# A change to a kernel

A Trainium2 kernel in Tile for eight cores. Each change is traced through the code before it is run; then its result is given, and at the end why.

## The inputs

From the reference program:

~~~python
D_MODEL = 1024
BATCH = 1
SEQ = 1024
DEPTH = 1
N_HEADS = 8
HEAD_DIM = 64
N_KV_HEADS = 2
GROUP = N_HEADS // N_KV_HEADS
ATTN_WIDTH = N_HEADS * HEAD_DIM
KV_WIDTH = 2 * N_KV_HEADS * HEAD_DIM
N_NSA_BRANCHES = 3
CMP_BLOCK = 32
CMP_STRIDE = 16
CMP_HIDDEN = 64
SEL_BLOCK = 64
SEL_TOP_N = 16
WINDOW = 512
Q_BLOCK = 128
POOL_GROUPS = 4
POOL_GROUP_DIM = 128
POOL_WIDTH = POOL_GROUPS * POOL_GROUP_DIM
POOL_WINDOWS = (2, 4, 8, 16)
N_MIXERS = 2
D_FF = 4 * D_MODEL
IN_WIDTH = ATTN_WIDTH + N_NSA_BRANCHES * KV_WIDTH + N_NSA_BRANCHES * N_HEADS + POOL_WIDTH + N_MIXERS * D_MODEL
EPS = 1e-6
NEG = -1e30
FORCE = 1e6
kernel_name = "nsa_pool_gated_hybrid"
_drawn_inputs = setup_float32
def setup_float32(seed: int = 0) -> dict:
    key = jax.random.key(0)
    ks = jax.random.split(key, 16)
    def nrm(k, shape, fan_in):
        return jax.random.normal(k, shape, jnp.float32) * (fan_in ** -0.5)
    def gain(k, shape):
        return 1.0 + 0.02 * jax.random.normal(k, shape, jnp.float32)
    return {
        "x": jax.random.normal(ks[0], (BATCH, SEQ, D_MODEL), jnp.float32),
        "norm1_g": gain(ks[1], (DEPTH, D_MODEL)),
        "w_in": nrm(ks[2], (DEPTH, D_MODEL, IN_WIDTH), D_MODEL),
        "cmp_pe": 0.02 * jax.random.normal(ks[3], (DEPTH, 2, CMP_BLOCK, HEAD_DIM), jnp.float32),
        "cmp_w1": nrm(ks[4], (DEPTH, 2, CMP_BLOCK, HEAD_DIM, CMP_HIDDEN), CMP_BLOCK * HEAD_DIM),
        "cmp_w2": nrm(ks[5], (DEPTH, 2, CMP_HIDDEN, HEAD_DIM), CMP_HIDDEN),
        "w_attn_proj": nrm(ks[6], (DEPTH, ATTN_WIDTH, D_MODEL), ATTN_WIDTH),
        "w_pool": nrm(ks[7], (DEPTH, POOL_GROUPS, POOL_GROUP_DIM, POOL_GROUP_DIM), POOL_GROUP_DIM),
        "pool_scale": gain(ks[8], (DEPTH, POOL_WIDTH)),
        "w_pool_proj": nrm(ks[9], (DEPTH, POOL_WIDTH, D_MODEL), POOL_WIDTH),
        "w_out": nrm(ks[10], (DEPTH, D_MODEL, D_MODEL), D_MODEL),
        "norm2_g": gain(ks[11], (DEPTH, D_MODEL)),
        "w_ff1": nrm(ks[12], (DEPTH, D_MODEL, D_FF), D_MODEL),
        "w_ff2": nrm(ks[13], (DEPTH, D_FF, D_MODEL), D_FF),
        "final_g": gain(ks[14], (D_MODEL,)),
    }
def setup_float32(seed=0):
    import zlib
    import numpy as np
    out = dict(_drawn_inputs(seed))
    spreads = {}
    factors = {'norm1_g': 4.742,
     'cmp_pe': 200.0,
     'pool_scale': 18.338,
     'norm2_g': 13.312,
     'final_g': 23.653}
    for name, (base, spread) in spreads.items():
        noise = np.random.default_rng([zlib.crc32(name.encode()), seed]).standard_normal(out[name].shape)
        drawn = base * np.exp(spread * noise) if base else spread * noise
        out[name] = __import__('jax').numpy.asarray(drawn.astype(out[name].dtype))
    for name, factor in factors.items():
        out[name] = (out[name] * factor).astype(out[name].dtype)
    return out
def setup_inputs():
    return {k: jnp.asarray(v).astype(jnp.bfloat16) for k, v in setup_float32(0).items()}
~~~

## The kernel

This version passes the check below. Parts that the changes do not touch are left out, as marked.

~~~python
from concourse import mybir
import concourse.bass as bass
from concourse.kernels.custom_comms.operand import DstId, remote_transfer
from concourse.libnrt import (
    TRN2_NUM_CORES_PER_NODE as NODE,
    PhysicalAddress,
    get_dma_mask_from_physical,
    logical_to_physical_core_id,
)
BF = mybir.dt.bfloat16
F32 = mybir.dt.float32
ALU = mybir.AluOpType
ACT = mybir.ActivationFunctionType
AX = mybir.AxisListType
ALL = [list(range(8))]
NEGM = -1e30
def input_shard_spec():
    return {"x": (None, ("core_a", "core_b", "hbm"), None)}
def kernel(tc, ins, outs):
    nc = tc.nc
    x_d = ins["x"][0]
    w_in_d = ins["w_in"][0].rearrange("(ko p) c -> p ko c", p=128)
    out_d = outs[0][0]
    from contextlib import ExitStack
    with ExitStack() as es:
        sb = es.enter_context(tc.sbuf_pool(name="sb", bufs=1))
        wp = es.enter_context(tc.sbuf_pool(name="wp", bufs=5))
        pb = es.enter_context(tc.psum_pool(name="pb", bufs=2))
        pm = es.enter_context(tc.psum_pool(name="pm", bufs=2))
        po = es.enter_context(tc.psum_pool(name="po", bufs=1))
        pf = es.enter_context(tc.psum_pool(name="pf", bufs=1))
        e1s = es.enter_context(ExitStack())
        e1 = e1s.enter_context(tc.sbuf_pool(name="e1", bufs=1))
        def big():
            return pb.tile([128, 1024], F32, name="big")
        def mm1(dt=F32):
            if dt == BF:
                return pm.tile([128, 1024], BF, name="mm1")
            return pm.tile([128, 512], F32, name="mm1")
        def one(pool, name, dt=F32):
            return pool.tile([128, 1024 if dt == BF else 512], dt, name=name)
        chain = []
        gate = []
        def sync_dep(inst, on, why):
            tc.add_manual_dep(inst.ins, on.ins.name,
                              mybir.DependencyInfo(mybir.DependencyClass.Sync, mybir.DependencyReason.DATA),
                              reason=why)
        def load(out, in_, depth=2):
            i = nc.sync.dma_start(out=out, in_=in_)
            if len(chain) >= depth:
                sync_dep(i, chain[-depth], "load pacing")
            if gate:
                sync_dep(i, gate.pop(), "exchange first")
            chain.append(i)
            return i
        pool_order = ExitStack()
        pool_order.enter_context(tc.manual_schedule(engines={mybir.EngineType.Pool}))
        zeros = sb.tile([128, 512], BF, name="zeros")
        nc.vector.memset(zeros[:], 0.0)
        warm = sb.tile([128, 1], F32, name="warm")
        nc.scalar.activation(warm[:], zeros[:, 0:1], ACT.Tanh)
        x_sb = sb.tile([128, 1024], BF, name="x_sb")
        nc.sync.dma_start(out=x_sb[:], in_=x_d)
        gv = e1.tile([20, 128], BF, name="gv")
        nc.sync.dma_start(out=gv[0:8, :], in_=ins["norm1_g"][0].rearrange("(a b) -> a b", b=128))
        wa = e1.tile([128, 8, 1304], BF, name="wa")
        for c0, c1 in ((512, 768), (768, 1152), (0, 256), (256, 512), (1152, 1304)):
            load(wa[:, :, c0:c1], w_in_d[:, :, c0:c1], depth=9)
        nc.sync.dma_start(out=gv[8:16, :], in_=ins["norm2_g"][0].rearrange("(a b) -> a b", b=128))
        nc.sync.dma_start(out=gv[16:20, :], in_=ins["pool_scale"][0].rearrange("(a b) -> a b", b=128))
        pe_sb = e1.tile([32, 2, 64], BF, name="pe_sb")
        nc.sync.dma_start(out=pe_sb[:], in_=ins["cmp_pe"][0].rearrange("b l d -> l b d"))
        wpi = sb.tile([128, 8, 512], BF, name="wpi")
# ... lines 74 to 80 stand in the diff
        ident = sb.tile([128, 128], BF, name="ident")
        ones = sb.tile([128, 128], BF, name="ones")
        mhalf = sb.tile([128, 1], F32, name="mhalf")
        nc.gpsimd.memset(mhalf[:], -0.5)
        nc.gpsimd.memset(ones[:], 1.0)
        nc.gpsimd.affine_select(out=ident[:], in_=ones[:], pattern=[[-1, 128]], compare_op=ALU.is_equal,
                                fill=0.0, base=0, channel_multiplier=1)
        gT = sb.tile([128, 20], F32, name="gT")
        t = mm1(BF)
        nc.tensor.transpose(t[:, 0:8], gv[0:8, :], ident[0:8, 0:8])
        nc.vector.tensor_copy(gT[:, 0:8], t[:, 0:8])
        def rms_rstd(src, name, pool):
            sq = pool.tile([128, 1024], BF, name="sq_junk")
            ss = pool.tile([128, 2], F32, name=f"ss_{name}")
            nc.scalar.activation(sq[:, 0:512], src[:, 0:512], ACT.Square, scale=1.0 / 32, accum_out=ss[:, 0:1])
            nc.vector.scalar_tensor_tensor(sq[:, 512:1024], src[:, 512:1024], 1.0 / 1024, src[:, 512:1024],
                                           op0=ALU.mult, op1=ALU.mult, accum_out=ss[:, 1:2])
            r = pool.tile([128, 1], F32, name=f"rs_{name}")
            nc.vector.tensor_scalar(r[:], ss[:, 0:1], ss[:, 1:2], 1e-6, op0=ALU.add, op1=ALU.add)
            nc.gpsimd.tensor_tensor(r[:], r[:], mhalf[:], op=ALU.pow)
            return r
        def norm_T(src, gcol, name, pool, hpool):
            r = rms_rstd(src, name, pool)
            xs = pool.tile([128, 1024], BF, name=f"xs_{name}")
            nc.vector.tensor_scalar(xs[:], src, r[:], None, op0=ALU.mult)
            hT = hpool.tile([128, 8, 128], BF, name=f"hT_{name}")
            ta = mm1(BF)[:, 0:640].rearrange("p (a b) -> p a b", a=5)
            tb = mm1(BF)[:, 0:384].rearrange("p (a b) -> p a b", a=3)
            for k in range(8):
                nc.tensor.transpose(ta[:, k, :] if k < 5 else tb[:, k - 5, :], xs[:, k * 128:(k + 1) * 128], ident[:])
            nc.vector.tensor_tensor(hT[:, 0:5, :], ta, gT[:, gcol:gcol + 5].unsqueeze(2).to_broadcast([128, 5, 128]),
                                    op=ALU.mult)
# ... lines 113 to 119 stand in the diff
        aug = e1.tile([128, 3, 8, 64], BF, name="aug")
        ci = e1.tile([1, 2, 64], F32, name="ci")
        caug = e1.tile([64, 64], BF, name="caug")
        zc = e1.tile([64, 1024], BF, name="zc")
        nc.vector.memset(aug[:], 0.0)
        nc.vector.memset(QK[64:128, :, 0, :], 0.0)
        nc.vector.memset(zc[:], 0.0)
        nc.gpsimd.iota(ii[:, :, 0], pattern=[[128, 8]], base=0, channel_multiplier=0,
                       allow_small_or_imprecise_dtypes=True)
        nc.gpsimd.iota(ii[:, :, 1], pattern=[[0, 8]], base=0, channel_multiplier=1,
                       allow_small_or_imprecise_dtypes=True)
# ... lines 131 to 136 stand in the diff
            nc.gpsimd.memset(aug[:, k, :, 32 + 8 * (k - 1):40 + 8 * (k - 1)], 1.0)
        hT = norm_T(x_sb[:], 0, "n1", e1, sb)
        nc.gpsimd.iota(ci[:, 0, :], pattern=[[128, 8], [0, 8]], base=0, channel_multiplier=0,
                       allow_small_or_imprecise_dtypes=True)
        nc.gpsimd.iota(ci[:, 1, :], pattern=[[0, 8], [16, 8]], base=31, channel_multiplier=0,
# ... lines 142 to 150 stand in the diff
            for k in range(8):
                nc.tensor.matmul(t[:, n * 128:(n + 1) * 128], lhsT=cols(k), rhs=hT[:, k, :],
                                 start=(k == 0), stop=(k == 7))
            return t[:, n * 128:(n + 1) * 128]
# ... lines 155 to 158 left out
        Cc = e1.tile([128, 2, 128], BF, name="Cc")
        for half in range(2):
            t = proj_T(one(po, "ops") if half else one(pf, "fill"), 0, cols(512 + 128 * half))
            for g in range(2):
                put(half, Cc[half * 64:half * 64 + 64, g, :], t[g * 64:g * 64 + 64])
        for g in range(2):
            nc.vector.tensor_copy(Csend[:, 4 * g:4 * g + 4, :], Cc[:, g, :].unsqueeze(1).to_broadcast([128, 4, 128]))
        Kc = e1.tile([64, 2, 2, 128], BF, name="Kc")
        for br in range(2):
            t = proj_T(mm1(), 0, cols(768 + 256 * br))
# ... lines 169 to 175 stand in the diff
            for n in range(2):
                c = a * 256 + n * 128
                proj_T(t, n, cols(c))
            tv = t[:, 0:256].rearrange("p (a b) -> p a b", a=2)
# ... lines 180 to 186 stand in the diff
        for br in range(2):
            t = one(po, "ops") if br else one(pf, "fill")
            c, n = ((896, 128), (1152, 152))[br]
            for k in range(8):
                nc.tensor.matmul(t[:, 0:n], lhsT=hT[:, k, :], rhs=wa[:, k, c:c + n], start=(k == 0), stop=(k == 7))
            if br:
                nc.scalar.activation(gth[:], t[:, 128:152], ACT.Tanh, scale=0.5)
            for g in range(2):
                lastN = put(br, Nsend[:, 4 * g:4 * g + 4, br * 65:br * 65 + 64],
                            t[:, g * 64:(g + 1) * 64].unsqueeze(1).to_broadcast([128, 4, 64]))
# ... lines 197 to 203 stand in the diff
            cc.remote_dma_broadcast_einops(QK[0:64].rearrange("p r a b -> p r (a b)"),
                                           Tsend[:].rearrange("p r a b -> p r (a b)"),
                                           remote_sem=cc.sems[2], rearrange=pat)
            cc.remote_dma_broadcast_einops(N[:], Nsend[:], remote_sem=cc.sems[1], rearrange=pat)
# ... lines 208 to 243 stand in the diff
            for j in range(8):
                nc.tensor.transpose(tv[64:128, j, :], aug[:, k, j, :], ident[:])
            put(k == 2, statq[64:128, :, :] if k == 0 else QK[64:128, :, k, :], tv[64:128])
        cib = e1.tile([1, 2, 64], BF, name="cib")
        nc.vector.tensor_copy(cib[:], ci[:])
        t = one(pf, "fill", BF)
        nc.tensor.transpose(t[:, 0:20], gv[:], ident[0:20, 0:20])
        nc.vector.tensor_copy(gT[:, 8:20], t[:, 8:20])
        peT = sb.tile([128, 32], BF, name="peT")
        t = one(pf, "fill", BF)
        nc.tensor.transpose(t[:, 0:32], pe_sb[:].rearrange("l b d -> l (b d)"), ident[0:32, 0:32])
        nc.vector.tensor_copy(peT[:], t[:, 0:32])
        t = one(po, "ops")
        for k in range(2):
            nc.tensor.matmul(t[0:64, k:k + 1], lhsT=cib[0:1, k, :], rhs=ones[0:1, 0:1], start=True, stop=True)
        nc.vector.tensor_copy(caug[:, 0:2], t[0:64, 0:2])
# ... lines 260 to 288 stand in the diff
            for v in range(2):
                nc.gpsimd.affine_select(out=bm[:, g, v, :], in_=bm[:, g, v, :], pattern=[[1, 128]],
                                        compare_op=ALU.is_ge, fill=0.0, base=0, channel_multiplier=-1)
# ... lines 292 to 309 stand in the diff
            for q in range(4):
# ... lines 311 to 321 stand in the diff
                load(w[:, q * 2:(q + 1) * 2, :], src_fn(q))
            return w
        wo = load_big(lambda q: ins["w_out"][0].rearrange("(ko p) c -> p ko c", p=128)[:, q * 2:q * 2 + 2, :])
        f1v = ins["w_ff1"][0].rearrange("(ko p) c -> p ko c", p=128)
        f2v = ins["w_ff2"][0].rearrange("(j p) c -> p j c", p=128)
        wf1 = [load_big(lambda q, m=m: f1v[:, q * 2:q * 2 + 2, m * 1024:(m + 1) * 1024]) for m in range(4)]
        fg = sb.tile([128, 1024], BF, name="fg")
        load(fg[:], ins["final_g"][:].unsqueeze(0).to_broadcast([128, 1024]))
        wf2 = [wp.tile([128, 8, 1024], BF, name="wbig") for _ in range(4)]
        for h in range(2):
            for m in range(4):
                for q in range(2):
                    load(wf2[m][:, q * 4:q * 4 + 4, h * 512:(h + 1) * 512],
                         f2v[:, m * 8 + q * 4:m * 8 + q * 4 + 4, h * 512:(h + 1) * 512])
        e1s.close()
        e2s = es.enter_context(ExitStack())
        e2 = e2s.enter_context(tc.sbuf_pool(name="e2", bufs=1, reuse_waits="tile"))
# ... lines 339 to 344 stand in the diff
                for b in range(2):
                    p = slice(b * 64, b * 64 + 64)
                    nc.tensor.matmul(t[p, 0:63], lhsT=w1[p, l, :], rhs=Cf[p, l:l + 993:16], start=(l == 0),
                                     stop=(l == 31))
            hx = e2.tile([128, 64], F32, name="hx")
            nc.scalar.activation(hx[:, 0:63], t[:, 0:63], ACT.Identity, bias=peb[:])
            h2_ = e2.tile([128, 64], F32, name="h2_")
            nc.vector.tensor_tensor(h2_[:, 0:63], hx[:, 0:63], hx[:, 0:63], op=ALU.mult)
            nc.vector.tensor_scalar(h2_[:, 0:63], h2_[:, 0:63], 0.044715, 1.0, op0=ALU.mult, op1=ALU.add)
            nc.vector.tensor_tensor(h2_[:, 0:63], h2_[:, 0:63], hx[:, 0:63], op=ALU.mult)
            nc.scalar.activation(h2_[:, 0:63], h2_[:, 0:63], ACT.Tanh, scale=0.7978845608028654)
            nc.vector.scalar_tensor_tensor(hg[:, 0:63], h2_[:, 0:63], 1.0, hx[:, 0:63], op0=ALU.add, op1=ALU.mult)
        def compress_out():
            t = one(po, "ops")
            nc.tensor.matmul(t[0:64, 0:64], lhsT=w2[0:64, :], rhs=hg[0:64, :], start=True, stop=True)
            nc.vector.tensor_scalar(KC[0:64, :], t[0:64, 0:64], 0.5, None, op0=ALU.mult)
            t = one(po, "ops")
            for z in range(2):
                nc.tensor.matmul(t[z * 64:z * 64 + 64, 0:64], lhsT=hg[64:128, :], rhs=w2[64:128, :], start=True,
                                 stop=True)
            nc.vector.tensor_scalar(VC[:, 0:64], t[:, 0:64], 0.5, None, op0=ALU.mult)
        slope = sb.tile([128, 1], F32, name="slope")
        nc.vector.tensor_copy(slope[64:68, :], N[64:68, 0, 133:134])
        nc.vector.tensor_scalar(QK[64:68, :, 0, :], statq[64:68], slope[64:68, :], None, op0=ALU.mult)
# ... lines 369 to 371 left out
        def cmp_attn():
            S = big()
            for i in range(8):
                sl = S[:, i * 64:(i + 1) * 64]
                nc.tensor.matmul(sl, lhsT=QK[0:68, i, 0, :], rhs=KC[0:68, :], start=True, stop=False)
                nc.tensor.matmul(sl, lhsT=cmask[:, i * 128:(i + 1) * 128], rhs=ident[0:64, 0:64], start=False,
                                 stop=True)
            Sv = S[:, 0:512].rearrange("p (a b) -> p a b", a=8)
            mc = e2.tile([128, 8], F32, name="mc")
            nc.vector.tensor_reduce(mc[:], Sv, axis=AX.X, op=ALU.max)
            nc.vector.tensor_scalar(mc[:], mc[:], -1e20, None, op0=ALU.max)
            sc = e2.tile([128, 8, 64], F32, name="sc")
# ... lines 384 to 394 stand in the diff
                nc.tensor.matmul(ob[z][:, i // 2, 0:65], lhsT=PcT[z * 64:z * 64 + 64, i // 2, :],
                                 rhs=VC[z * 64:z * 64 + 64, :], start=True, stop=True)
            rc = e2.tile([128, 8], F32, name="rc")
            for z in range(2):
                nc.vector.tensor_scalar(rc[:, z::2], ob[z][:, :, 64], 1e-30, None, op0=ALU.max)
            nc.vector.reciprocal(rc[:], rc[:])
            nc.vector.tensor_tensor(rc[:], rc[:], N[:, :, 130], op=ALU.mult)
            for z in range(2):
                nc.vector.tensor_tensor(ocw[:, z::2, :], ob[z][:, :, 0:64],
                                        rc[:, z::2].unsqueeze(2).to_broadcast([128, 4, 64]), op=ALU.mult)
        def max_pass(hf):
            for jj in range(2):
                i = hf * 2 + jj
                for br in range(2):
                    k0 = 0 if br == 0 else max(0, i - 4)
                    S = big()
                    n = i + 1 - k0
                    for c0 in range(0, n, 4):
                        cn = min(4, n - c0)
                        last = c0 + cn == n
                        edge = br == 1 and c0 == 0 and i >= 4
                        nc.tensor.matmul(S[:, c0 * 128:(c0 + cn) * 128], lhsT=QK[0:KR, i, 0, :],
                                         rhs=QK[0:KR, k0 + c0:k0 + c0 + cn, 1 + br, :], start=True,
                                         stop=not (last or edge))
                        if last:
                            nc.tensor.matmul(S[:, (n - 1) * 128:n * 128], lhsT=ident[:], rhs=tri[:], start=False,
                                             stop=not edge)
                        if edge:
                            nc.tensor.matmul(S[:, 0:128], lhsT=ident[:], rhs=edg[:], start=False, stop=True)
                    nc.vector.tensor_reduce(mx[hf][:, br, i:i + 1], S[:, 0:n * 128], axis=AX.X, op=ALU.max)
                    yield
            nm = sb.tile([128, 16], BF, name=f"nm{hf}")
            nc.vector.tensor_scalar(nm[:], mx[hf][:].rearrange("p a b -> p (a b)"), -1e20, -1.0, op0=ALU.max,
                                    op1=ALU.mult)
            t = mm1(BF)
            nc.tensor.transpose(t[96:112, 0:128], nm[:], ident[:], tile_position=(0, 96))
            nc.vector.tensor_tensor(
                QK[96:112, hf * 2:hf * 2 + 2, 0, :],
                t[96:112, 0:128].unsqueeze(1).to_broadcast([16, 2, 128]),
                dsel[96:112, hf * 2:hf * 2 + 2].unsqueeze(2).to_broadcast([16, 2, 128]), op=ALU.mult)
            yield
        wsum = []
        last_pv = [None]
        def exp_pass(hf):
            q_lo = hf * 2
            got = []
            for br in range(2):
# ... lines 442 to 457 left out
                for b0, bk in enumerate(banks):
                    S = mm1()
# ... lines 460 to 479 left out
            ops = one(po, "ops")
# ... lines 481 to 500 left out
        def flush(eng=nc.gpsimd):
            while wsum:
                q_lo, wt = wsum.pop(0)
                eng.tensor_tensor(o_all[:, q_lo:q_lo + 2, :], wt[:, :, 0, :], ocw[:, q_lo:q_lo + 2, :],
                                        op=ALU.add)
        th = sb.tile([128, 2, 8, 128], BF, name="th")
        def merge_gate(m, c4):
# ... lines 508 to 514 left out
            nc.scalar.activation(th[:, m, c4 * 4:c4 * 4 + 4, :].rearrange("p a b -> p (a b)"), t[:], ACT.Tanh,
                                 scale=0.5)
        bb = sb.tile([128, 8, 128], BF, name="bb")
        def pool_branch():
# ... lines 519 to 532 left out
            nc.vector.tensor_tensor(yp[:], t[:].rearrange("p (a b) -> p a b", a=4),
                                    gT[:, 16:20].unsqueeze(2).to_broadcast([128, 4, 128]), op=ALU.mult)
            for q in range(2):
                t = one(pf, "fill")
                for c in range(4):
                    for g in range(4):
                        nc.tensor.matmul(t[:, c * 128:(c + 1) * 128], lhsT=wpp[:, g, (q * 4 + c) * 128:(q * 4 + c + 1) * 128],
                                         rhs=yp[:, g, :], start=(g == 0), stop=(g == 3))
                yield
                nc.vector.scalar_tensor_tensor(bb[:, q * 4:q * 4 + 4, :], th[:, 1, q * 4:q * 4 + 4, :], 1.0,
                                               t[:].rearrange("p (a b) -> p a b", a=4), op0=ALU.add, op1=ALU.mult)
        def run(*streams):
            streams = [iter(x) for x in streams]
            while streams:
                for x in list(streams):
                    if next(x, run) is run:
                        streams.remove(x)
        def some(x, n):
            for _ in range(n):
                if next(x, run) is run:
# ... lines 553 to 582 stand in the diff
        omf = om[:].rearrange("p a b -> p (a b)")
        for g in range(4):
            nc.tensor.transpose(tv[:, g, :], omf[:, g * 128:(g + 1) * 128], ident[:])
        nc.vector.tensor_copy(oT[:], tv)
        yT = lt.tile([128, 8, 128], BF, name="yT")
        for q in range(2):
            t = mm1()
            tv = t[:].rearrange("p (a b) -> p a b", a=4)
            for c in range(4):
                for g in range(4):
                    nc.tensor.matmul(tv[:, c, :], lhsT=wap[:, g, (q * 4 + c) * 128:(q * 4 + c + 1) * 128],
                                     rhs=oT[:, g, :], start=(g == 0), stop=(g == 3))
            ya = lt.tile([128, 4, 128], BF, name=f"ya{q}")
            nc.vector.scalar_tensor_tensor(ya[:], th[:, 0, q * 4:q * 4 + 4, :], 1.0, tv, op0=ALU.add, op1=ALU.mult)
            nc.vector.tensor_tensor(yT[:, q * 4:q * 4 + 4, :], ya[:], bb[:, q * 4:q * 4 + 4, :], op=ALU.add)
        pc = ((0, 512), (512, 768), (768, 1024))
        xp = [one(po, "ops"), one(pf, "fill"), big()]
        for p, (c0, c1) in zip(xp, pc):
            nc.tensor.matmul(p[:, 0:c1 - c0], lhsT=two[:], rhs=x_sb[:, c0:c1], start=True, stop=False)
# ... lines 602 to 607 left out
        for n, (p, (c0, c1)) in enumerate(zip(xp, pc)):
# ... lines 609 to 615 left out
              pb.tile([128, 2048], BF, name="big")[:, 0:256].rearrange("p (a b) -> p a b", a=2)]
# ... lines 617 to 624 left out
        for p, (c0, c1) in zip(xp, pc):
            nc.scalar.activation(x2[:, c0:c1], p[:, 0:c1 - c0], ACT.Copy, scale=0.5)
        def sumsq(src, n, out, eng):
            sq = lt.tile([128, 512], BF, name="sqj")
            if eng is nc.scalar:
                nc.scalar.activation(sq[:, 0:n], src, ACT.Square, scale=1.0 / 32, accum_out=out)
            else:
                nc.vector.scalar_tensor_tensor(sq[:, 0:n], src, 1.0 / 1024, src, op0=ALU.mult, op1=ALU.mult,
                                               accum_out=out)
        ss2 = lt.tile([128, 2], F32, name="ss2")
        r2 = lt.tile([128, 1], F32, name="r2")
        for q in range(2):
            sumsq(x2[:, q * 512:(q + 1) * 512], 512, ss2[:, q:q + 1], nc.vector)
        nc.vector.tensor_scalar(r2[:], ss2[:, 0:1], ss2[:, 1:2], 1e-6, op0=ALU.add, op1=ALU.add)
        nc.vector.reciprocal(r2[:], r2[:])
        fT = lt.tile([128, 32, 128], BF, name="fT")
        for j4 in range(8):
            t = mm1()
# ... lines 643 to 646 left out
                for k in range(8):
                    nc.tensor.matmul(t[:, jj * 128:(jj + 1) * 128], lhsT=w[:, k, c:c + 128], rhs=h2T[:, k, :],
                                     start=(k == 0), stop=(k == 7))
            fr = lt.tile([128, 512], BF, name=f"fr{j4 % 2}")
# ... lines 651 to 661 stand in the diff
                                 stop=(j == 31))
            nc.vector.scalar_tensor_tensor(x3[:, c0:c1], acc[:, 0:c1 - c0], r2[:], x2[:, c0:c1], op0=ALU.mult,
# ... lines 664 to 686 stand in the diff
                r = lg % 8
# ... lines 688 to 705 stand in the diff
~~~

## The check

Each version is built for the chip and then run in the instruction-level simulator with its race detector on. The run must end, and the outputs must be finite and agree with the reference within bounds. A version can fail by a data race, a semaphore race, a deadlock, NaN or inf, wrong values, a read of memory that it has not written, or a refusal by the build. The simulator fills memory that was never written with NaN and refuses most reads of bytes that still belong to an earlier tile. Tile gives a tile its slot at its first write; tiles of one tag take their slots in the order in which the code first writes them, while other ready work may be reordered; a deadlock over slots is found when the kernel is built.

## Change 1, to the kernel above

~~~diff
--- before.py
+++ after.py
@@ -74,7 +74,6 @@
         w1 = sb.tile([128, 32, 64], BF, name="w1")
         w2 = sb.tile([128, 64], BF, name="w2")
         w1v = ins["cmp_w1"][0].rearrange("b l d h -> b d l h")
-        load(w1[0:64, :, :], w1v[0], depth=3)
         wt_ps = mm1()
         for _ in range(14):
             nc.tensor.matmul(wt_ps[:], lhsT=zeros[:, 0:128], rhs=zeros[:], start=True, stop=True)
@@ -113,7 +112,7 @@
             for k in range(5, 8):
                 nc.scalar.activation(hT[:, k, :], tb[:, k - 5, :], ACT.Copy, scale=gT[:, gcol + k:gcol + k + 1])
             return hT
-        Nsend = e1.tile([128, 8, 136], BF, name="Nsend")
+        Nsend = e1.tile([128, 8, 144], BF, name="Nsend")
         QK = sb.tile([128, 8, 3, 128], BF, name="QK")
         KC = sb.tile([128, 64], BF, name="KC")
         ii = e1.tile([128, 8, 2], F32, name="ii")
@@ -131,6 +130,10 @@
         nc.gpsimd.memset(Nsend[:], 1.0)
         for s in range(8):
             nc.gpsimd.memset(Nsend[:, s, 133:134], 2.0 ** -(s + 1))
+        nc.gpsimd.memset(Nsend[:, :, 134:144], 0.0)
+        for s in range(8):
+            c = 133 + s if s else 142
+            nc.gpsimd.memset(Nsend[:, s, c:c + 1], 1.0)
         nc.gpsimd.memset(aug[:, 0, :, 0:2], 1.0)
         for k in (1, 2):
             nc.gpsimd.memset(aug[:, k, :, 2:4], 1.0)
@@ -142,9 +145,27 @@
                        allow_small_or_imprecise_dtypes=True)
         nc.gpsimd.memset(caug[:], 0.0)
         nc.gpsimd.memset(caug[:, 2:4], 1.0)
-        pid = nc.gpsimd.partition_id()
-        prev = nc.gpsimd.snap((pid + 7) % 8)
-        nz = nc.gpsimd.snap((pid + 7) // 8)
+        tri = sb.tile([128, 128], BF, name="tri")
+        nc.gpsimd.affine_select(out=tri[:], in_=zeros[:, 0:128], pattern=[[-1, 128]], compare_op=ALU.is_ge,
+                                fill=NEGM, base=0, channel_multiplier=1)
+        edg = sb.tile([128, 128], BF, name="edg")
+        nc.gpsimd.affine_select(out=edg[:], in_=zeros[:, 0:128], pattern=[[1, 128]], compare_op=ALU.is_gt,
+                                fill=NEGM, base=0, channel_multiplier=-1)
+        dsel = sb.tile([128, 8], BF, name="dsel")
+        nc.gpsimd.memset(dsel[:], 0.0)
+        for b in range(2):
+            nc.gpsimd.affine_select(out=dsel[96:112, :], in_=dsel[96:112, :], pattern=[[-1, 8]],
+                                    compare_op=ALU.not_equal, fill=1.0, base=-8 * b, channel_multiplier=1)
+        cmask = sb.tile([64, 1024], BF, name="cmask")
+        nc.gpsimd.affine_select(out=cmask[:], in_=zc[:], pattern=[[1, 1024]], compare_op=ALU.is_ge,
+                                fill=NEGM, base=-31, channel_multiplier=-16)
+        VC = sb.tile([128, 65], BF, name="VC")
+        nc.gpsimd.memset(VC[:, 64:65], 1.0)
+        mx = [sb.tile([128, 2, 8], F32, name=f"mx{i}") for i in range(4)]
+        for i in range(4):
+            nc.gpsimd.memset(mx[i][:], 0.0)
+        two = sb.tile([128, 128], BF, name="two")
+        nc.gpsimd.tensor_scalar(two[:], ident[:], 2.0, None, op0=ALU.mult)
         Tsend = e1.tile([64, 8, 3, 128], BF, name="Tsend")
         Csend = e1.tile([128, 8, 128], BF, name="Csend")
         def proj_T(t, n, cols):
@@ -169,7 +190,7 @@
             for g in range(2):
                 put(br, Kc[:, g, br, :], t[g * 64:g * 64 + 64])
         for g in range(2):
-            nc.vector.tensor_copy(Tsend[:, 4 * g:4 * g + 4, 1:3, :],
+            lastK = nc.vector.tensor_copy(Tsend[:, 4 * g:4 * g + 4, 1:3, :],
                                   Kc[:, g, :, :].unsqueeze(1).to_broadcast([64, 4, 2, 128]))
         for a in range(2):
             t = big()
@@ -180,7 +201,7 @@
             for z in range(2):
                 dst = Tsend[:, 4 * a + z:4 * a + 4:2, 0, :]
                 if a:
-                    lastT = nc.scalar.activation(dst, tv[z * 64:z * 64 + 64], ACT.Copy, scale=0.125)
+                    nc.scalar.activation(dst, tv[z * 64:z * 64 + 64], ACT.Copy, scale=0.125)
                 else:
                     nc.vector.tensor_scalar(dst, tv[z * 64:z * 64 + 64], 0.125, None, op0=ALU.mult)
         gth = e1.tile([128, 24], F32, name="gth")
@@ -197,7 +218,7 @@
         lastN = nc.vector.tensor_scalar(Nsend[:, :, 130:133], gth[:].rearrange("p (h b) -> p h b", b=3), 0.5, 0.5,
                                         op0=ALU.mult, op1=ALU.add)
         C = sb.tile([128, 8, 128], BF, name="C")
-        N = sb.tile([128, 8, 136], BF, name="N")
+        N = sb.tile([128, 8, 144], BF, name="N")
         with tc.collective(replica_groups=ALL, shared_outs=[QK[0:64], C[:], N[:]], sems=3) as cc:
             pat = "R p S f -> S p R f"
             cc.remote_dma_broadcast_einops(C[:], Csend[:], remote_sem=cc.sems[0], rearrange=pat)
@@ -208,36 +229,22 @@
             cc.wait_inc(cc.sems[0], 16, acquire=[C[:]])
             cc.wait_inc(cc.sems[2], 16, acquire=[QK[0:64]])
             cc.wait_inc(cc.sems[1], 16, acquire=[N[:]])
+        gate.append(lastK)
+        load(w1[0:64, :, :], w1v[0], depth=9)
         gate.append(lastN)
-        load(w1[64:128, :, :], w1v[1])
-        load(w2[:], ins["cmp_w2"][0].rearrange("b h e -> (b h) e"))
+        load(w1[64:128, :, :], w1v[1], depth=9)
+        load(w2[:], ins["cmp_w2"][0].rearrange("b h e -> (b h) e"), depth=9)
         for q in range(2):
-            load(wpi[:, q * 4:q * 4 + 4, :], w_in_d[:, q * 4:q * 4 + 4, 1304:1816])
-        tri = sb.tile([128, 128], BF, name="tri")
-        nc.gpsimd.affine_select(out=tri[:], in_=zeros[:, 0:128], pattern=[[-1, 128]], compare_op=ALU.is_ge,
-                                fill=NEGM, base=0, channel_multiplier=1)
-        edg = sb.tile([128, 128], BF, name="edg")
-        nc.gpsimd.affine_select(out=edg[:], in_=zeros[:, 0:128], pattern=[[1, 128]], compare_op=ALU.is_gt,
-                                fill=NEGM, base=0, channel_multiplier=-1)
-        dsel = sb.tile([128, 8], BF, name="dsel")
-        nc.gpsimd.memset(dsel[:], 0.0)
-        for b in range(2):
-            nc.gpsimd.affine_select(out=dsel[96:112, :], in_=dsel[96:112, :], pattern=[[-1, 8]],
-                                    compare_op=ALU.not_equal, fill=1.0, base=-8 * b, channel_multiplier=1)
-        cmask = sb.tile([64, 1024], BF, name="cmask")
-        nc.gpsimd.affine_select(out=cmask[:], in_=zc[:], pattern=[[1, 1024]], compare_op=ALU.is_ge,
-                                fill=NEGM, base=-31, channel_multiplier=-16)
-        VC = sb.tile([128, 65], BF, name="VC")
-        nc.gpsimd.memset(VC[:, 64:65], 1.0)
-        mx = [sb.tile([128, 2, 8], F32, name=f"mx{i}") for i in range(4)]
-        for i in range(4):
-            nc.gpsimd.memset(mx[i][:], 0.0)
-        two = sb.tile([128, 128], BF, name="two")
-        nc.gpsimd.tensor_scalar(two[:], ident[:], 2.0, None, op0=ALU.mult)
+            load(wpi[:, q * 4:q * 4 + 4, :], w_in_d[:, q * 4:q * 4 + 4, 1304:1816], depth=3)
         statq = sb.tile([128, 8, 128], BF, name="statq")
         nc.vector.tensor_scalar(aug[:, 0, :, 2:4], ii[:], -1.0, None, op0=ALU.mult)
         for k in (1, 2):
             nc.vector.tensor_copy(aug[:, k, :, 0:2], ii[:])
+        pool_order.close()
+        pe_order = ExitStack()
+        pe_order.enter_context(tc.manual_schedule(engines={mybir.EngineType.PE}))
+        pool_order = ExitStack()
+        pool_order.enter_context(tc.manual_schedule(engines={mybir.EngineType.Pool}))
         for k in range(3):
             t = mm1(BF)
             tv = t[:].rearrange("p (a b) -> p a b", a=8)
@@ -260,29 +267,35 @@
         t = one(po, "ops", BF)
         nc.tensor.transpose(t[64:128, 0:64], caug[:], ident[0:64, 0:64])
         nc.vector.tensor_copy(KC[64:128, :], t[64:128, 0:64])
-        t = big()
-        for b in range(2):
-            p = slice(b * 64, b * 64 + 64)
-            for l in range(32):
-                nc.tensor.matmul(t[p, 64:65], lhsT=w1[p, l, :], rhs=peT[p, l:l + 1], start=(l == 0), stop=(l == 31))
-        peb = sb.tile([128, 1], F32, name="peb")
-        nc.vector.tensor_copy(peb[:], t[:, 64:65])
+        wt_ps = big()
+        for _ in range(8):
+            nc.tensor.matmul(wt_ps[:, 0:512], lhsT=zeros[:, 0:128], rhs=zeros[:], start=True, stop=True)
         u = sb.tile([128, 512], BF, name="u")
-        t = one(pf, "fill")
-        for k in range(8):
-            nc.tensor.matmul(t[:], lhsT=hT[:, k, :], rhs=wpi[:, k, :], start=(k == 0), stop=(k == 7))
-        nc.vector.tensor_copy(u[:], t[:])
         uall = sb.tile([128, 8, 512], BF, name="uall")
-        with tc.collective(replica_groups=ALL, shared_outs=[uall[96:128]], sems=1) as cc:
-            cc.remote_dma_broadcast_einops(uall[96:128], u[96:128], remote_sem=cc.sems[0], repeat="R p f -> S p R f")
-            cc.wait_inc(cc.sems[0], 16, acquire=[uall[96:128]])
+        uh = sb.tile([128, 512], BF, name="uh")
+        def u_proj():
+            t = one(pf, "fill")
+            for h in range(2):
+                for k in range(h * 4, h * 4 + 4):
+                    nc.tensor.matmul(t[:], lhsT=hT[:, k, :], rhs=wpi[:, k, :], start=(k == 0), stop=(k == 7))
+                yield
+            nc.vector.tensor_copy(u[:], t[:])
+            with tc.collective(replica_groups=ALL, shared_outs=[uall[96:128]], sems=1) as cc:
+                cc.remote_dma_broadcast_einops(uall[96:128], u[96:128], remote_sem=cc.sems[0],
+                                               repeat="R p f -> S p R f")
+                cc.wait_inc(cc.sems[0], 16, acquire=[uall[96:128]])
+            hs = uall
+            for R in range(8):
+                nc.gpsimd.tensor_scalar(hs[96:128, R, :], uall[96:128, R, :], self_[96:128, R:R + 1], None, op0=ALU.mult)
+            nc.gpsimd.tensor_tensor(hs[96:128, 0:4, :], hs[96:128, 0:4, :], hs[96:128, 4:8, :], op=ALU.add)
+            nc.gpsimd.tensor_tensor(hs[96:128, 0:2, :], hs[96:128, 0:2, :], hs[96:128, 2:4, :], op=ALU.add)
+            nc.gpsimd.tensor_tensor(uh[96:128, :], hs[96:128, 0, :], hs[96:128, 1, :], op=ALU.add)
         WIN = (2, 4, 8, 16)
         rec = sb.tile([128, 16], BF, name="rec")
         for c in range(16):
             nc.gpsimd.memset(rec[:, c:c + 1], 1.0 / (c + 1))
         bm = sb.tile([128, 4, 2, 128], BF, name="bm")
-        bh2 = sb.tile([128, 4, 2, 128], BF, name="bh2")
-        nc.gpsimd.memset(bh2[96:128], 0.0)
+        bhs = sb.tile([128, 4, 128], BF, name="bhs")
         for g, w in enumerate(WIN):
             nc.gpsimd.memset(bm[:, g, :, :], 1.0 / w)
             nc.gpsimd.tensor_copy(bm[:, g, 0, 0:w], rec[:, 0:w])
@@ -292,18 +305,19 @@
                 nc.gpsimd.affine_select(out=bm[:, g, v, :], in_=bm[:, g, v, :], pattern=[[-1, 128]],
                                         compare_op=ALU.is_ge, fill=0.0, base=w - 1, channel_multiplier=1)
                 nc.gpsimd.tensor_tensor(bm[:, g, v, :], bm[:, g, v, :], ident[:], op=ALU.subtract)
-            nc.gpsimd.memset(bh2[96:128, g, 1, :], 1.0 / w)
-            nc.gpsimd.affine_select(out=bh2[96:128, g, 1, :], in_=bh2[96:128, g, 1, :], pattern=[[-1, 128]],
+            nc.gpsimd.memset(bhs[96:128, g, :], 1.0 / w)
+            nc.gpsimd.affine_select(out=bhs[96:128, g, :], in_=bhs[96:128, g, :], pattern=[[-1, 128]],
                                     compare_op=ALU.is_ge, fill=0.0, base=w - 1 - 32, channel_multiplier=1)
         bms = sb.tile([128, 4, 128], BF, name="bms")
-        bhs = sb.tile([128, 4, 128], BF, name="bhs")
-        uh = sb.tile([128, 512], BF, name="uh")
-        nc.gpsimd.tensor_copy(bms[:], bm[:, :, bass.ds(nz, 1), :])
-        nc.gpsimd.tensor_copy(bhs[96:128], bh2[96:128, :, bass.ds(nz, 1), :])
-        nc.gpsimd.tensor_copy(uh[96:128, :], uall[96:128, bass.ds(prev, 1), :])
+        self_ = sb.tile([128, 9], F32, name="self_")
+        nc.gpsimd.tensor_copy(self_[:], N[:, 0, 134:143])
+        nc.gpsimd.tensor_tensor(bm[:, :, 0, :], bm[:, :, 0, :], bm[:, :, 1, :], op=ALU.subtract)
+        nc.gpsimd.tensor_scalar(bm[:, :, 0, :], bm[:, :, 0, :], self_[:, 8:9], None, op0=ALU.mult)
+        nc.gpsimd.tensor_tensor(bms[:], bm[:, :, 0, :], bm[:, :, 1, :], op=ALU.add)
         pool_order.close()
         wpl = sb.tile([128, 4, 128], BF, name="wpl")
-        wpl_load = lambda: load(wpl[:], ins["w_pool"][0].rearrange("g c d -> c g d"))
+        wpp = sb.tile([128, 4, 1024], BF, name="wpp")
+        wap = sb.tile([128, 4, 1024], BF, name="wap")
         wmg = []
         for m in (1, 0):
             w = wp.tile([128, 8, 1024], BF, name="wbig")
@@ -311,11 +325,14 @@
                 c = 1816 + m * 1024 + q * 256
                 load(w[:, :, q * 256:(q + 1) * 256], w_in_d[:, :, c:c + 256])
             wmg.append(w)
-        wpl_load()
-        wpp = sb.tile([128, 4, 1024], BF, name="wpp")
-        load(wpp[:], ins["w_pool_proj"][0].rearrange("(g c) d -> c g d", c=128))
-        wap = sb.tile([128, 4, 1024], BF, name="wap")
-        load(wap[:], ins["w_attn_proj"][0].rearrange("(g c) d -> c g d", c=128))
+            if m:
+                load(wpl[:], ins["w_pool"][0].rearrange("g c d -> c g d"))
+                for q in range(2):
+                    load(wpp[:, q * 2:q * 2 + 2, :],
+                         ins["w_pool_proj"][0].rearrange("(g c) d -> c g d", c=128)[:, q * 2:q * 2 + 2, :])
+        for q in range(2):
+            load(wap[:, q * 2:q * 2 + 2, :],
+                 ins["w_attn_proj"][0].rearrange("(g c) d -> c g d", c=128)[:, q * 2:q * 2 + 2, :])
         def load_big(src_fn, name="wbig"):
             w = wp.tile([128, 8, 1024], BF, name=name)
             for q in range(4):
@@ -339,6 +356,14 @@
         Cf = C[:].rearrange("p r t -> p (r t)")
         hg = e2.tile([128, 64], BF, name="hg")
         nc.vector.memset(hg[:, 63:64], 0.0)
+        peb = sb.tile([128, 1], F32, name="peb")
+        def pe_bias():
+            t = one(po, "ops")
+            for b in range(2):
+                p = slice(b * 64, b * 64 + 64)
+                for l in range(32):
+                    nc.tensor.matmul(t[p, 64:65], lhsT=w1[p, l, :], rhs=peT[p, l:l + 1], start=(l == 0), stop=(l == 31))
+            nc.vector.tensor_copy(peb[:], t[:, 64:65])
         def compress_mm():
             t = one(po, "ops")
             for l in range(32):
@@ -384,11 +409,15 @@
             nc.vector.tensor_tensor(sc[:], Sv, mc[:].unsqueeze(2).to_broadcast([128, 8, 64]), op=ALU.subtract)
             Pc = e2.tile([128, 512], BF, name="Pc")
             nc.scalar.activation(Pc[:], sc[:].rearrange("p a b -> p (a b)"), ACT.Exp)
-            t = one(po, "ops", BF)
+            yield
+            yield
+            yield
+            t = mm1(BF)
             for a in range(4):
                 nc.tensor.transpose(t[:, a * 128:(a + 1) * 128], Pc[:, a * 128:(a + 1) * 128], ident[:])
             PcT = e2.tile([128, 4, 128], BF, name="PcT")
             nc.vector.tensor_copy(PcT[:].rearrange("p a b -> p (a b)"), t[:, 0:512])
+            yield
             ob = [big()[:, 0:512].rearrange("p (a b) -> p a b", a=4) for _ in range(2)]
             for i in range(8):
                 z = i % 2
@@ -553,30 +582,33 @@
                     return
                 yield
         def fillers():
+            yield from u_proj()
             yield from merge_gate(1, 0)
             yield from merge_gate(1, 1)
             yield from pool_branch()
             yield from merge_gate(0, 0)
             yield from merge_gate(0, 1)
-        with tc.manual_schedule(engines={mybir.EngineType.PE}):
-            fill = fillers()
-            compress_mm()
-            run(max_pass(0))
-            run(max_pass(1), exp_pass(0))
-            compress_out()
-            run(max_pass(2), exp_pass(1), some(fill, 2))
-            cmp_attn()
-            run(max_pass(3), exp_pass(2), some(fill, 6))
-            flush()
-            run(exp_pass(3), some(fill, 6))
-            flush(nc.vector)
-            run(fill)
+        fill = fillers()
+        m0 = max_pass(0)
+        run(some(m0, 4))
+        pe_bias()
+        compress_mm()
+        run(m0)
+        run(max_pass(1), exp_pass(0), some(fill, 3))
+        compress_out()
+        run(max_pass(2), exp_pass(1), some(fill, 2))
+        run(max_pass(3), exp_pass(2), cmp_attn(), some(fill, 6))
+        flush()
+        run(exp_pass(3), some(fill, 6))
+        flush(nc.vector)
         om = sb.tile([128, 8, 64], BF, name="om")
         with tc.collective(replica_groups=ALL, shared_outs=[om[:]], sems=1) as cc:
             cc.remote_dma_broadcast_einops(om[:], o_all[:], remote_sem=cc.sems[0], rearrange="R p S f -> S p R f")
             cc.wait_inc(cc.sems[0], 16, acquire=[om[:]])
         e2s.close()
         lt = es.enter_context(tc.sbuf_pool(name="lt", bufs=1, reuse_waits="tile"))
+        run(fill)
+        pe_order.close()
         oT = lt.tile([128, 4, 128], BF, name="oT")
         t = mm1(BF)
         tv = t[:, 0:512].rearrange("p (a b) -> p a b", a=4)
@@ -651,11 +683,11 @@
             nc.scalar.activation(fr[:], t[:], ACT.Relu)
             nc.vector.tensor_tensor(fT[:, j4 * 4:j4 * 4 + 4, :].rearrange("p a b -> p (a b)"), fr[:], fr[:], op=ALU.mult)
         x3 = lt.tile([128, 1024], F32, name="x3")
-        xg = lt.tile([128, 1024], F32, name="xg")
-        of = lt.tile([128, 1024], BF, name="of")
         ss3 = lt.tile([128, 4], F32, name="ss3")
-        r3 = lt.tile([128, 2], F32, name="r3")
-        for n, (c0, c1) in enumerate(((0, 512), (512, 896), (896, 1024))):
+        PC = ((0, 512), (512, 896), (896, 1024))
+        xg = [lt.tile([128, c1 - c0], BF, name=f"xg{c0}") for c0, c1 in PC]
+        ssum = lt.tile([128, 1], F32, name="ssum")
+        for n, (c0, c1) in enumerate(PC):
             acc = big()
             for j in range(32):
                 nc.tensor.matmul(acc[:, 0:c1 - c0], lhsT=fT[:, j, :], rhs=wf2[j // 8][:, j % 8, c0:c1], start=(j == 0),
@@ -664,23 +696,17 @@
                                            op1=ALU.add)
             if n < 2:
                 sumsq(x3[:, c0:c1], c1 - c0, ss3[:, n:n + 1], nc.scalar)
-                nc.gpsimd.tensor_tensor(xg[:, c0:c1], x3[:, c0:c1], fg[:, c0:c1], op=ALU.mult)
             else:
-                nc.vector.tensor_scalar(r3[:, 0:1], ss3[:, 0:1], ss3[:, 1:2], 1e-6, op0=ALU.add, op1=ALU.add)
-                sumsq(x3[:, c0:c1], 128, ss3[:, 2:3], nc.vector)
-        nc.vector.tensor_tensor(r3[:, 0:1], r3[:, 0:1], ss3[:, 2:3], op=ALU.add)
-        nc.gpsimd.tensor_tensor(r3[:, 1:2], r3[:, 0:1], mhalf[:], op=ALU.pow)
-        nc.scalar.activation(of[:, 0:384], xg[:, 0:384], ACT.Copy, scale=r3[:, 1:2])
-        nc.vector.tensor_scalar(of[:, 384:512], xg[:, 384:512], r3[:, 1:2], None, op0=ALU.mult)
-        nc.vector.tensor_scalar(of[:, 512:896], xg[:, 512:896], r3[:, 1:2], None, op0=ALU.mult)
-        nc.vector.scalar_tensor_tensor(of[:, 896:1024], x3[:, 896:1024], r3[:, 1:2], fg[:, 896:1024], op0=ALU.mult,
-                                       op1=ALU.mult)
-        outr = out_d.rearrange("(r p) f -> p r f", r=8)
-        nc.sync.dma_start(out=outr[:, 0, :], in_=of[:])
-        ev = wp.tile([128, 2, 8, 512], BF, name="wbig")
+                nc.vector.tensor_scalar(ss3[:, 3:4], ss3[:, 0:1], ss3[:, 1:2], 1e-6, op0=ALU.add, op1=ALU.add)
+                sumsq(x3[:, c0:c1], 128, ss3[:, 2:3], nc.scalar)
+            nc.vector.tensor_tensor(xg[n][:, 0:c1 - c0], x3[:, c0:c1], fg[:, c0:c1], op=ALU.mult)
+        nc.vector.tensor_tensor(ssum[:], ss3[:, 3:4], ss3[:, 2:3], op=ALU.add)
+        ev = lt.tile([128, 8, 1024], BF, name="ev")
+        evs = lt.tile([128, 8], F32, name="evs")
         nc.gpsimd.memset(ev[:], 0.0)
+        nc.gpsimd.memset(evs[:], 1.0)
         nodes = [[logical_to_physical_core_id(lg, par, trn_type="TRN2") for lg in range(NODE)] for par in range(2)]
-        with tc.collective(replica_groups=ALL, shared_outs=[ev[:]], sems=3) as cc:
+        with tc.collective(replica_groups=ALL, shared_outs=[ev[:], evs[:]], sems=3) as cc:
             for arm in tc.SwitchCoreId([mybir.EngineType.Pool], n=NODE if nodes[0] == nodes[1] else 4 * NODE):
                 phys = nodes[arm.node_id_4 & 1]
                 lg = phys.index(arm.pa.phys)
@@ -688,18 +714,29 @@
                 masks = [get_dma_mask_from_physical(phys[lg - r + q], phys[lg - r]) for q in range(8)]
                 if r:
                     pa = PhysicalAddress.from_phys(phys[lg - r])
-                    for h in range(2):
-                        cc.remote_dma_fused([remote_transfer(
-                            dst_ids=[DstId(rid=pa.rid, pnc=pa.pnc)], dma_engine_mask=masks[r],
-                            remote_sem=cc.sems[0 if r < 4 else 1 + h].sem, src=of[:, h * 512:(h + 1) * 512],
-                            dst=ev[:, h, r, :])])
+                    def to0(h, src, dst):
+                        return remote_transfer(dst_ids=[DstId(rid=pa.rid, pnc=pa.pnc)], dma_engine_mask=masks[r],
+                                               remote_sem=cc.sems[h].sem, src=src, dst=dst)
+                    for h, (c0, c1) in enumerate(PC):
+                        cc.remote_dma_fused([to0(h, xg[h][:], ev[:, r, c0:c1])])
+                    cc.remote_dma_fused([to0(2, ssum[:], evs[:, r:r + 1])])
                 else:
-                    n = [bin(m).count("1") for m in masks]
-                    cc.wait_entry_barrier(synchronizes=[ev[:]])
-                    cc.wait_inc(cc.sems[0], 2 * sum(n[1:4]), acquire=[ev[:, :, 1:4, :]])
-                    cc.wait_inc(cc.sems[1], sum(n[4:8]), acquire=[ev[:, 0, 4:8, :]])
-                    cc.wait_inc(cc.sems[2], sum(n[4:8]), acquire=[ev[:, 1, 4:8, :]])
-        for h in range(2):
-            nc.sync.dma_start(out=outr[:, 1:4, h * 512:(h + 1) * 512], in_=ev[:, h, 1:4, :])
-        for h in range(2):
-            nc.sync.dma_start(out=outr[:, 4:8, h * 512:(h + 1) * 512], in_=ev[:, h, 4:8, :])
+                    n = sum(bin(m).count("1") for m in masks[1:])
+                    cc.wait_entry_barrier(synchronizes=[ev[:], evs[:]])
+                    for h, (c0, c1) in enumerate(PC):
+                        cc.wait_inc(cc.sems[h], n * (2 if h == 2 else 1),
+                                    acquire=[ev[:, 1:8, c0:c1]] + ([evs[:, 1:8]] if h == 2 else []))
+        for h, (c0, c1) in enumerate(PC):
+            nc.vector.tensor_copy(ev[:, 0, c0:c1], xg[h][:])
+        nc.vector.tensor_copy(evs[:, 0:1], ssum[:])
+        rs = lt.tile([128, 8], F32, name="rs")
+        nc.gpsimd.tensor_tensor(rs[:], evs[:], mhalf[:].to_broadcast([128, 8]), op=ALU.pow)
+        outr = out_d.rearrange("(r p) f -> p r f", r=8)
+        ob = wp.tile([128, 8, 1024], BF, name="wbig")
+        for r in range(8):
+            if r % 4 == 1:
+                nc.scalar.activation(ob[:, r, :], ev[:, r, 0:1024], ACT.Copy, scale=rs[:, r:r + 1])
+            else:
+                nc.vector.tensor_scalar(ob[:, r, :], ev[:, r, 0:1024], rs[:, r:r + 1], None, op0=ALU.mult)
+            if r % 2:
+                nc.sync.dma_start(out=outr[:, r - 1:r + 1, :], in_=ob[:, r - 1:r + 1, :])
~~~

### Trace

1. Hunks in order.
- The `w1[0:64]` load moves below the first collective. `Nsend` and `N` widen to 144 columns, and columns 134:144 get flags.
- `pid`, `prev`, `nz` go. `tri`, `edg`, `dsel`, `cmask`, `VC`, `mx`, `two` move up on Pool.
- `lastT` becomes `lastK`, and load depths and gates change.
- A PE manual order opens at the `aug` transposes and closes after `run(fill)`, with a second Pool order nested inside it.
- The `peb` matmuls become `pe_bias` (tag `ops`). The `u` projection and its collective become the generator `u_proj` (tag `fill`). Eight warm-up matmuls write a `big`.
- `bh2` goes; `bms` and `uh` are selected through `self_`.
- The `wpl`, `wpp`, `wap` loads move. `cmp_attn` becomes a generator, with its transpose in `mm1`.
- `run(fill)` moves after `e2s.close()`.
- The tail sends unscaled BF `xg` and `ssum`; the root scales into `ob`.

2. Do the flags pick the right core? `c = 133 + s if s else 142`: s=1 writes 134, s=4 writes 137, s=7 writes 140, s=0 writes 142. Slot s goes to core s, which reads `N[:, 0, 134:143]`. Core 1 has `self_[0]`=1, core 4 has `self_[3]`=1, core 7 has `self_[6]`=1, and core 0 has only `self_[8]`=1. Column 133 keeps the slope, since no c equals 133. The later writes cover 0:64, 65:129 and 130:133, so the flags survive.

3. Are the selected values those of the old indices? Old `prev` was (pid+7)%8, and the masked sum over R keeps `uall` entry pid-1. On core 0 all eight factors are zero, so `uh` is zero there; that replaces the zeroed variant 0 of `bh2`. `bms` is (bm0-bm1)*flag+bm1: exactly bm1 off core 0, and bm0 within bf16 rounding on core 0. All factors are finite, and `uall[96:128]` is fully received before use by `acquire=[uall[96:128]]`. The in-place sums 8 to 4 to 2 to 1 use disjoint halves on the same partitions, so each Q7 core reads only what it wrote itself.

4. Who writes `self_` before `u_proj` reads it? `self_` is a later local of the function, but the generator body first runs inside `run(max_pass(1), exp_pass(0), some(fill, 3))`, after `nc.gpsimd.tensor_copy(self_[:], N[:, 0, 134:143])` has been traced. `N` comes from the first collective. The name and the bytes both exist by then.

5. Are the moved Pool ops fed? `tri` and `edg` read `zeros`, `cmask` reads `zc`, and `two` reads `ident`; all three are written in lines above. The first Pool order holds these before the exchange and none waits on the exchange. No cycle arises there.

6. Load pacing. `chain` holds five `wa` entries when `w1[0:64]` is issued, so depth 9 adds nothing; the `lastK` gate is a vector copy fed by `wa`. The second half waits on `lastN`, likewise. The first `wpi` load (depth 3) waits on the first `w1` load. All waits point backwards.

7. Slots of `wbig` (5). wmg takes 1-2, wo 3, wf1 4-7, wf2 8-11, `ob` 12. wf1[2] waits for wmg[0], wf1[3] for wmg[1]; wf2 waits for wo and wf1[0..2]; `ob` reuses the slot of wf1[3]. The queue puts `wpl`, `wpp`, `wap` before wo, so nothing the gates need sits behind a blocked load. The remaining gate matmuls are traced before the output projection, whose `yT` reads `th` and `bb`, which matches this order.

8. Does the generator `u_proj` hold `fill` badly? `pf` has one slot. Trip h=0 runs k=0..3 with start at k=0, h=1 runs k=4..7 with stop at k=7, with a yield after each. Fillers run one after another, so within them no other `fill` is written between. The other matmuls go to other tiles, and per the Trainium skill's PSUM page `first_mm` clears only its own bank. `u` is copied out before the next gate.

9. `some(m0, 4)`: `max_pass(0)` yields four times in its loops and once after `nm`. The first run stops after the fourth; `run(m0)` resumes with `nm`. `pe_bias` writes column 64 on both partition halves and reads exactly that column, before `compress_mm` uses `peb`.

10. Can `cmp_attn` starve `pb`? Its `S` is read by the reduce and by `sc` before its first yield. The two `ob` tiles need both slots, are written within one step, and are read before the generator ends. `max_pass` reads its `S` before each yield, so both slots free without later PE work. The `mm1` transpose is copied at once. What `exp_pass` holds in `mm1` is left out. `flush()` comes after this run, so `ocw` is written by then; the old order ran `exp_pass(0)` and `exp_pass(1)` before `cmp_attn`, too.

11. Does `run(fill)` after `e2s.close()` touch `e2`? The bodies that allocate are left out. Fill steps before it are 3+2+6+6=17 against 14 before; two yields belong to `u_proj`, leaving 15, so the old fillers are no less advanced than at the old `run(fill)`. Whether a closed pool is used by the rest cannot be read from the printed lines.

12. Tail counts. Each sender posts masks[r] bits to sems 0 and 1 once and to sem 2 twice (`xg[2]`, `ssum`). Root waits n, n, 2n with n summed over masks[1:]; at 16 bits per mask that would be 112, 112, 224. Each wait needs the full total, so no partial mix can satisfy it. Destinations `ev[:, r, c0:c1]` and `evs[:, r:r+1]` are disjoint, and the root's memsets stand before the collective, which names both tiles in `shared_outs`.

13. Tail values. `ss3[:, 3]` is ss0+ss1+eps; adding ss2 gives the mean square plus eps. pow -0.5 per row gives `rs`, and `ob` = x3*fg*rs with one extra bf16 rounding. Row 0 comes from local copies. Nonroot cores hold zeros and ones, so they stay finite. Output pairs (0,1)..(6,7) are stored after both rows. `mhalf` broadcast along the free dimension is a legal Pool operand, and the scales are F32 [128,1].

14. Space. Printed `sb` tiles come to about 75,000 bytes, plus roughly 4,000 for small or unseen ones; `wp` is 81,920. Printed `lt` tiles: oT 1,024, yT 2,048, ya 2,048, sqj 1,024, fT 8,192, fr 2,048, x3 4,096, xg 2,048, `ev` 16,384, with x2 and h2T perhaps 6,144, or 45,056. The total is near 206,000 against about 212,992 usable (208 KiB in the Trainium skill's SBUF page). The margin is several KiB but rests on unseen tiles, so the total cannot be formed exactly.

15. Weighing: no printed line yields a certain fault. Residual risks are space in `lt`, then the hidden pools of the late fillers, then slot order under the long PE order. The riskiest new access is the root's read of `evs` and `ev`, closed by the `n * (2 if h == 2 else 1)` wait with its acquire list. The forecast is a pass.

Verdict before the run: it passes the check (chance of passing: 77 in 100).

### Result

The version passed the check.

## Why change 1 passed

A near version produced NaN or inf:

~~~text
concourse.bass_interp.WorkerFailure: Worker process crashed during simulation: 2 (exit code 1), 3 (exit code 1), 5 (exit code 1), 6 (exit code 1)
Worker 2 raised bass_rust.NonfiniteError: rs_3444 has 128 nonfinite elements, 100%
(The other workers' errors are in this exception's `raised`, and on stderr.)
~~~

From that version to this one (the hunks that bear on the fault; one other is left out):

~~~diff
--- before.py
+++ after.py
@@ -701,10 +701,11 @@
                 sumsq(x3[:, c0:c1], 128, ss3[:, 2:3], nc.scalar)
             nc.vector.tensor_tensor(xg[n][:, 0:c1 - c0], x3[:, c0:c1], fg[:, c0:c1], op=ALU.mult)
-        nc.vector.tensor_tensor(last, ss3[:, 3:4], ss3[:, 2:3], op=ALU.add)
-        ev = lt.tile([128, 8, 1032], BF, name="ev")
+        nc.vector.tensor_tensor(ssum[:], ss3[:, 3:4], ss3[:, 2:3], op=ALU.add)
+        ev = lt.tile([128, 8, 1024], BF, name="ev")
+        evs = lt.tile([128, 8], F32, name="evs")
         nc.gpsimd.memset(ev[:], 0.0)
-        evp = [ev[:, :, 0:512], ev[:, :, 512:896], ev[:, :, 896:1026]]
+        nc.gpsimd.memset(evs[:], 1.0)
         nodes = [[logical_to_physical_core_id(lg, par, trn_type="TRN2") for lg in range(NODE)] for par in range(2)]
-        with tc.collective(replica_groups=ALL, shared_outs=[ev[:]], sems=3) as cc:
+        with tc.collective(replica_groups=ALL, shared_outs=[ev[:], evs[:]], sems=3) as cc:
             for arm in tc.SwitchCoreId([mybir.EngineType.Pool], n=NODE if nodes[0] == nodes[1] else 4 * NODE):
                 phys = nodes[arm.node_id_4 & 1]
@@ -714,18 +715,21 @@
                 if r:
                     pa = PhysicalAddress.from_phys(phys[lg - r])
-                    for h in range(3):
-                        cc.remote_dma_fused([remote_transfer(
-                            dst_ids=[DstId(rid=pa.rid, pnc=pa.pnc)], dma_engine_mask=masks[r],
-                            remote_sem=cc.sems[h].sem, src=xg[h][:], dst=evp[h][:, r, :])])
+                    def to0(h, src, dst):
+                        return remote_transfer(dst_ids=[DstId(rid=pa.rid, pnc=pa.pnc)], dma_engine_mask=masks[r],
+                                               remote_sem=cc.sems[h].sem, src=src, dst=dst)
+                    for h, (c0, c1) in enumerate(PC):
+                        cc.remote_dma_fused([to0(h, xg[h][:], ev[:, r, c0:c1])])
+                    cc.remote_dma_fused([to0(2, ssum[:], evs[:, r:r + 1])])
                 else:
                     n = sum(bin(m).count("1") for m in masks[1:])
-                    cc.wait_entry_barrier(synchronizes=[ev[:]])
-                    for h in range(3):
-                        cc.wait_inc(cc.sems[h], n, acquire=[evp[h][:, 1:8, :]])
+                    cc.wait_entry_barrier(synchronizes=[ev[:], evs[:]])
+                    for h, (c0, c1) in enumerate(PC):
+                        cc.wait_inc(cc.sems[h], n * (2 if h == 2 else 1),
+                                    acquire=[ev[:, 1:8, c0:c1]] + ([evs[:, 1:8]] if h == 2 else []))
         for h, (c0, c1) in enumerate(PC):
-            nc.vector.tensor_copy(ev[:, 0, c0:c0 + xg[h].shape[1]], xg[h][:])
+            nc.vector.tensor_copy(ev[:, 0, c0:c1], xg[h][:])
+        nc.vector.tensor_copy(evs[:, 0:1], ssum[:])
         rs = lt.tile([128, 8], F32, name="rs")
-        nc.vector.tensor_copy(rs[:], ev[:, :, 1024:1026].bitcast(F32)[:, :, 0])
-        nc.gpsimd.tensor_tensor(rs[:], rs[:], mhalf[:].to_broadcast([128, 8]), op=ALU.pow)
+        nc.gpsimd.tensor_tensor(rs[:], evs[:], mhalf[:].to_broadcast([128, 8]), op=ALU.pow)
         outr = out_d.rearrange("(r p) f -> p r f", r=8)
         ob = wp.tile([128, 8, 1024], BF, name="wbig")
~~~

The delicate place is the root-only gather in the tail. Every core runs `nc.gpsimd.tensor_tensor(rs[:], evs[:], mhalf[:].to_broadcast([128, 8]), op=ALU.pow)`, but only the arm with `r` equal to 0 receives sums. The waits do not help the others: a declared count is padded at the join on other arms, and padding brings no data. On a non-root core, columns 1 to 7 of `evs` therefore keep their fill. `nc.gpsimd.memset(evs[:], 1.0)` makes that fill 1, and 1 to the power -0.5 is 1.

The near version kept each sum in two BF columns of `ev`, read as `ev[:, :, 1024:1026].bitcast(F32)`, and filled all of `ev` with `nc.gpsimd.memset(ev[:], 0.0)`. Zero to the power -0.5 is inf. The message lists workers 2, 3, 5 and 6 as crashed and prints the error of worker 2 alone, which names `rs`. `rs` has 128 x 8 = 1024 elements, so 128 at 100% is likely one column, read as `rs[:, r:r+1]`. Only column 0 was overwritten with the core's own sum.

The deciding rule comes from the code (the fill value and the power) and is confirmed by the message.

On a chip. No chip run of this version is shown, and a pass in the simulator leaves that open.

The trace in hindsight. The forecast was right. Step 13 decided it: "Nonroot cores hold zeros and ones, so they stay finite" closes exactly the fault that the near version showed, although step 15 then named the root's reads as the riskiest access. Step 12's 112 and 224 hold for 7 masks of 16 bits, which step 12 itself assumes. Step 14's `lt` sum of 45,056 recounts. Step 10 left `exp_pass` open, step 11 left the late fillers open, and step 14 rested on unseen tiles. The pass settles these for the build and the simulator: space sufficed, no slot deadlock arose, and the moved `run(fill)` reads nothing that the checker refuses.

To carry over. When a gather fills a buffer on one core but every core runs the arithmetic after it, check that the fill value left on the other cores is finite under that arithmetic, as with a -0.5 power.
